# A change to a kernel

A Trainium2 kernel in Tile. Each change is traced through the code before it is run; then its result is given, and at the end why.

## The inputs

From the reference program:

~~~python
D_MODEL = 1024
BATCH = 1
SEQ = 512
DEPTH = 2
MEM_LEN = 256
BRANCH_WIDTH = D_MODEL // 2
N_BRANCH = 4
RWKV_HEAD_DIM = 64
RWKV_HEADS = BRANCH_WIDTH // RWKV_HEAD_DIM
RWKV_LORA = 64
RWKV_GN_EPS = 64e-5
MLA_NOPE = 64
MLA_ROPE = 32
MLA_V = 64
MLA_HEADS = BRANCH_WIDTH // MLA_V
MLA_Q_LORA = 3 * D_MODEL // 8
MLA_KV_LORA = D_MODEL // 4
ROPE_THETA = 10000.0
Q_BLOCK = 128
CONV_KERNEL = 31
XATTN_HEADS = 4
XATTN_HEAD_DIM = BRANCH_WIDTH // XATTN_HEADS
DEEPNORM_ALPHA = (2.0 * DEPTH) ** 0.25
DEEPNORM_BETA = (8.0 * DEPTH) ** -0.25
LN_EPS = 1e-5
RMS_EPS = 1e-6
MASK_VALUE = -1e30
RWKV_SHIFT_COLS = 3 * BRANCH_WIDTH + 2 * RWKV_LORA
SPLIT_SIZES = (
    RWKV_SHIFT_COLS, BRANCH_WIDTH,
    MLA_Q_LORA, MLA_KV_LORA, MLA_ROPE, BRANCH_WIDTH,
    2 * BRANCH_WIDTH, BRANCH_WIDTH,
    BRANCH_WIDTH, BRANCH_WIDTH,
    N_BRANCH * D_MODEL,
)
SPLIT_POINTS = tuple(int(s) for s in np.cumsum(SPLIT_SIZES)[:-1])
IN_COLS = int(sum(SPLIT_SIZES))
~~~

The reference program's inputs, by name, type and shape:

~~~text
x: float32 [1, 512, 1024]
mem: float32 [1, 256, 1024]
positions: int32 [1, 512]
w_in: float32 [2, 1024, 10016]
b_gate: float32 [2, 4, 1024]
rwkv_mu: float32 [2, 1664]
rwkv_w0: float32 [2, 512]
rwkv_w2: float32 [2, 64, 512]
rwkv_a0: float32 [2, 512]
rwkv_a2: float32 [2, 64, 512]
rwkv_k_k: float32 [2, 512]
rwkv_k_a: float32 [2, 512]
rwkv_r_k: float32 [2, 8, 64]
rwkv_lnx_g: float32 [2, 512]
rwkv_lnx_b: float32 [2, 512]
mla_q_norm: float32 [2, 384]
mla_w_uq: float32 [2, 384, 768]
mla_kv_norm: float32 [2, 256]
mla_w_ukv: float32 [2, 256, 1024]
conv_w: float32 [2, 31, 512]
conv_b: float32 [2, 512]
conv_ln_g: float32 [2, 512]
conv_ln_b: float32 [2, 512]
xattn_w_mem_kv: float32 [2, 1024, 1024]
w_o_branch: float32 [2, 4, 512, 1024]
w_out: float32 [2, 1024, 1024]
ln_g: float32 [2, 1024]
ln_b: float32 [2, 1024]
~~~

## The kernel

This version passes the check below. Parts that the changes do not touch are left out, as marked.

~~~python
import math
from contextlib import ExitStack
import numpy as np
import concourse.bass as bass
import concourse.tile as tile
from concourse import mybir
from concourse._compat import with_exitstack
F32 = mybir.dt.float32
F32R = mybir.dt.float32r
BF16 = mybir.dt.bfloat16
I32 = mybir.dt.int32
U8 = mybir.dt.uint8
# ... lines 13 to 15 left out
PSUM = bass.MemoryType.PSUM
# ... lines 17 to 43 left out
_CPARTS = [
    ("ident", 128), ("bones2", 2), ("rn", 8), ("mstr", 64),
    ("minc", 64), ("moff", 64), ("m16", 16), ("bm", 4), ("id2", 128),
# ... lines 47 to 54 left out
class Plan:
# ... lines 56 to 69 left out
        self.slots = {}
# ... lines 71 to 105 left out
    def _step(self, task):
# ... lines 107 to 113 left out
        if cond in ("pe", "small"):
            task[0] += self.lat("", "PE")
    def run(self, stream):
        blocked, over, last = None, False, 0.0
        while True:
# ... lines 119 to 127 left out
            due = min((x for x in self.tasks if not callable(x[2])),
                      key=lambda x: max(x[0], wait) if x[2] == "small" else x[0], default=None)
            at = due and (max(due[0], wait) if due[2] == "small" else due[0])
            if blocked == "pe" or callable(blocked) and blocked() or isinstance(blocked, float) and blocked <= now:
                blocked = None
            if due is not None and at <= now:
                self._step(due)
# ... lines 135 to 140 left out
            else:
                times = [due[0]] if due is not None else []
# ... lines 143 to 153 left out
    def due(self, *aps):
        self.t = max(self.t, *(self.done.get(a.tensor.name, (0.0, ""))[0] for a in aps))
# ... lines 156 to 161 left out
        self.plan, self.eng, self.key = plan, eng, key
# ... lines 163 to 189 left out
class Space:
    def __init__(self, plan, pool, bufs):
        self.plan, self.pool, self.bufs, self.live = plan, pool, bufs, 0
    def take(self, shape, name, n=1, how="pe"):
        while self.live > self.bufs - n:
            yield lambda: self.live <= self.bufs - n
        self.live += n
        ts = [self.tile(shape, F32, "ps", name + "x" * i) for i in range(n)]
        self.plan.due(*ts)
        yield how
        return ts
    def free(self, n=1):
        self.live -= n
    def tile(self, shape, dt, tag, name, bufs=None):
        t = self.pool.tile(shape, dt, tag=tag, name=name, **({} if bufs is None else {"bufs": bufs}))
# ... lines 205 to 207 left out
def trunk_kernel(ctx: ExitStack, tc: tile.TileContext, A, out, dbg=None):
    nc = tc.nc
    plan = Plan(tc.keep_in_program_order)
    V, S, G = Engine(plan, nc.vector, "DVE"), Engine(plan, nc.scalar, "ACT"), Engine(plan, nc.gpsimd, "POOL")
    def MM(o, lhsT, rhs, start, stop, four=False):
        n = 1
        for d in rhs.shape[1:]:
            n *= d
        k, m = lhsT.shape[0], lhsT.shape[-1]
        plan.shape(64 if k <= 64 else 128, 64 if m <= 64 else 128)
        if max(k, m) <= 64:
            c = max(0.42 * n + 1.0, 29.0) if four else max(0.83 * n + 12.0, 59.0)
        elif rhs.dtype != F32 or n < 16:
            c = max(0.4167 * n + 13.0, 109.0) * (2 if rhs.dtype == F32 else 1)
        elif m <= 64:
            c = 0.83 * n + 3.0
        else:
            c = 1.667 * n + 5.0
        plan.op("PE", c, _names(o), _names(lhsT, rhs))
        plan.keep(nc.tensor.matmul(o, lhsT, rhs, start=start, stop=stop))
# ... lines 228 to 238 left out
        return Space(plan, ctx.enter_context(tc.tile_pool(bufs=bufs, **k)), bufs)
    cp = pool(1, name="cp")
    xp = pool(8, name="xp")
    wp = pool(WH, name="wp")
# ... lines 243 to 246 left out
    pa = pool(2, name="pa", space=PSUM)
# ... lines 248 to 255 left out
        pg.bufs = bufs
# ... lines 257 to 259 left out
    def st(name, cols, bufs=8, dt=F32):
# ... lines 261 to 265 left out
    def cc(n):
        return cst[:, CCOL[n][0]:CCOL[n][1]]
    ident, bones2 = cc("ident"), cc("bones2")
    reset = cp.tile([128, 256], BF16, tag="reset", name="reset")
    G.memset(reset, 1.0)
    G.memset(reset[:, 0:256:64], 0.0)
    warm = pp.tile([128, 512], F32, tag="pp", name="warm")
    for i in range(18):
        MM(warm[:, 0:256], reset[:, 0:128], reset, start=True, stop=True)
# ... lines 275 to 279 left out
    G.memset(zero, 0.0)
    mhalf = cp.tile([128, 8], F32, tag="mhalf", name="mhalf")
    G.memset(mhalf, -0.5)
    tsh = cp.tile([128, 512], F32, tag="tsh", name="tsh")
    G.memset(tsh[:, 0:1], 0.0)
    hpads = [cp.tile([128, 542], F32, tag=f"hpad{i}", name=f"hpad{i}") for i in range(2)]
    for t in hpads:
        G.memset(t[:, 0:30], 0.0)
# ... lines 288 to 300 left out
    def params(l):
        prm = cp.tile([128, NP], F32, tag="prm", name=f"prm{l}", bufs=2)
        DMA(prm, A["prm"][l])
        plan.due(prm)
        yield
        h = prm[:, PCOL["w0"]:]
        V.tensor_scalar(out=h, in0=h, scalar1=0.5, scalar2=None, op0=ALU.mult)
        g = PCOL["cln_g"]
        hp = cp.tile([128, 8], F32, tag="hprm", name=f"hprm{l}", bufs=2)
        V.tensor_scalar(out=hp, in0=prm[:, g:g + 8], scalar1=0.5, scalar2=None, op0=ALU.mult)
        om = cp.tile([128, 17], F32, tag="om", name=f"om{l}", bufs=2)
        V.tensor_scalar(out=om[:, 0:13], in0=prm[:, 0:13], scalar1=-1.0, scalar2=1.0, op0=ALU.mult, op1=ALU.add)
        ka = PCOL["k_a"]
        V.tensor_scalar(out=om[:, 13:17], in0=prm[:, ka:ka + 4], scalar1=-1.0, scalar2=1.0, op0=ALU.mult, op1=ALU.add)
# ... lines 315 to 318 left out
    def rotary(pi, invf):
# ... lines 320 to 322 left out
        V.tensor_tensor(
            out=ang.rearrange("p (a b) -> p a b", a=4),
            in0=pf.unsqueeze(2).to_broadcast([128, 4, 16]),
            in1=invf.unsqueeze(1).to_broadcast([128, 4, 16]), op=ALU.mult)
        magic = 1.5 * 2.0 ** 23
        V.tensor_scalar(out=n, in0=ang, scalar1=1.0 / (2.0 * math.pi), scalar2=magic, op0=ALU.mult, op1=ALU.add)
        V.tensor_scalar(out=n, in0=n, scalar1=magic, scalar2=None, op0=ALU.subtract)
        rest = 2.0 * math.pi
        for p in (6.0, 0.28125, 15.0 / 8192.0, 27.0 / 2 ** 18, None):
            piece = rest if p is None else p
            rest -= piece
            V.scalar_tensor_tensor(out=ang, in0=n, scalar=-piece, in1=ang, op0=ALU.mult, op1=ALU.add)
            yield
        V.tensor_scalar(out=ang, in0=ang, scalar1=3.1415925, scalar2=-3.1415925, op0=ALU.min, op1=ALU.max)
        S.activation(sin.rearrange("p a b -> p (a b)"), ang, AF.Sin)
        V.scalar_tensor_tensor(out=n, in0=ang, scalar=-1.0, in1=ang, op0=ALU.mult, op1=ALU.max)
        V.tensor_scalar(out=n, in0=n, scalar1=-1.0, scalar2=math.pi / 2, op0=ALU.mult, op1=ALU.add)
# ... lines 340 to 344 left out
        V.tensor_tensor(out=dst_l, in0=src, in1=dst_h.bitcast(F32), op=ALU.subtract)
    wlive = {"raw": 0, "hl": {}}
    x0 = []
    def weights(name, src, parts, last=False):
        wlive["raw"] += 1
        cols = sum(parts)
        raw = wp.tile([128, 1024], F32, tag="wr", name=name, bufs=WR)[:, 0:cols]
# ... lines 352 to 361 left out
        def run():
            e = 0
            if last:
                for i, (w, c) in enumerate(zip(ws, parts)):
# ... lines 366 to 382 left out
        def half(i, c):
# ... lines 384 to 389 left out
        if name in ("w0", "w1"):
            for i, c in enumerate(parts):
                plan.spawn(half(i, c), plan.done[f"w0{i}" if first else raw.tensor.name][0])
# ... lines 393 to 401 left out
    def mm3(o, lh, ll, rh, rl, first, last):
        MM(o, lh, rl, start=first, stop=False)
        MM(o, lh, rh, start=False, stop=False)
        MM(o, ll, rh, start=False, stop=last)
# ... lines 406 to 412 left out
        ps = pp.tile([128, cols], F32, tag="pp", name="ps_" + name)
# ... lines 414 to 424 left out
    def wide(get, ps, lhs, wait=None):
# ... lines 426 to 451 left out
    def rstd_of(dst, src, scale, eps):
        n = src.shape[-1]
        if isinstance(scale, float):
            G.tensor_scalar(out=dst, in0=src, scalar1=scale, scalar2=eps, op0=ALU.mult, op1=ALU.add)
        else:
            G.tensor_tensor(out=dst, in0=src, in1=scale, op=ALU.mult)
            G.tensor_scalar(out=dst, in0=dst, scalar1=1.0, scalar2=eps, op0=ALU.mult, op1=ALU.add)
        G.tensor_tensor(out=dst, in0=dst, in1=mhalf[:, 0:n], op=ALU.pow)
    HALF = [slice(0, 64), slice(64, 128)]
# ... lines 461 to 469 left out
        return Space(plan, phase[0].enter_context(tc.tile_pool(name=name, bufs=1, reuse_waits="tile")), 1)
    def close_phase():
        phase[0].close()
    def memory_items(l):
        ms = []
        res = {}
        def load(pool):
# ... lines 477 to 483 left out
            for i, (h, lo) in enumerate(hl):
                plan.due(raws[i])
# ... lines 486 to 499 left out
        def values(get):
            if l:
                ps = yield from pg.take([128, 512], f"pmv{l}", 2)
            else:
                ps = [pp.tile([128, 512], F32, tag="pp", name=f"pmv0_{l}")]
                ps += yield from pa.take([128, 512], f"pmv1_{l}")
            yield from wide(get, ps, lambda k, b: [x[:, 128 * b:128 * b + 128] for x in ms[k]])
            def after():
# ... lines 508 to 511 left out
                if l == 0:
                    pa.free()
# ... lines 514 to 519 left out
    def layer_items(l):
        items = []
        L = {}
# ... lines 523 to 532 left out
        def ch_item(i, name, after, ready=None, picked=None):
# ... lines 534 to 542 left out
        def begin(get):
            if l == 0:
# ... lines 545 to 552 left out
                def splits():
                    for k in range(8):
                        plan.due(x0[k])
# ... lines 556 to 569 left out
        def begin_rwkv(get):
# ... lines 571 to 577 left out
            for h in range(2):
                for half in HALF:
                    DMA(raws[h][half], A["w2a2"][l, HALF[h]])
            def parts():
                for h in range(2):
                    plan.due(raws[h])
# ... lines 584 to 586 left out
        def mix(i, ps, dst):
            S.activation(tsh[:, 1:512], ps[:, 0:511], AF.Copy, scale=pr("mu", i))
            V.scalar_tensor_tensor(out=dst, in0=ps, scalar=PRM[l][2][:, i:i + 1], in1=tsh, op0=ALU.mult, op1=ALU.add)
        def wlal(ps):
# ... lines 591 to 593 left out
            for h in range(2):
                m = L["lora"][h][2]
                S.copy(m[HALF[h]], x[HALF[h]])
                V.tensor_tensor(out=m[HALF[1 - h]], in0=x[HALF[h]], in1=m.bitcast(F32)[HALF[h]], op=ALU.subtract)
        state = [None] * 4
        L["yr"] = [None] * 4
        L["units"] = L["chains"] = L["mids"] = L["subs"] = L["read"] = L["fronts"] = L["backs"] = L["ends"] = 0
        quads = [(cp, c2, h) for cp in range(2) for c2 in range(2) for h in range(2)]
        SUB = range(2)
        def chunks(ap):
            return ap.rearrange("p (a b) w -> p b a w", b=2)
        def by2(ap):
            return ap.rearrange("p (a b) w -> p a b w", a=2)
        def both(ap):
            return ap.rearrange("p s (c w) -> p (s c) w", w=64)
        def rwkv_unit(j0, hf, rkv):
            t = f"_{l}_{j0}_{hf}"
            un = j0 + hf
            cs = slice(256 * hf, 256 * hf + 256)
            rr, kr, vr = ([x[n][:, cs] for x in rkv] for n in "rkv")
            js = list(enumerate((j0, j0 + 1)))
            om = PRM[l][2]
            bm = cc("bm")
            def rk(tag, shape, name=None, dt=F32, bufs=1):
                return L["rp"].tile([128] + shape, dt, tag=tag, name=(name or tag) + t, bufs=bufs)
            yield lambda: L["mids"] == un
            th, ta = rk("s0", [2, 256], "th"), rk("s1", [2, 256], "ta")
            for s, j in js:
                z, = yield from pa.take([128, 2, 256], f"zw{s}" + t)
                for i, (h, lo, x) in enumerate(L["lora"]):
                    MM(z[:, i, :], h[:, 128 * j:128 * j + 128], x[:, cs], start=True, stop=False)
                    MM(z[:, i, :], lo[:, 128 * j:128 * j + 128], x[:, cs], start=False, stop=True)
# ... lines 626 to 628 left out
                pa.free()
            S.activation(th, th, AF.Copy, scale=KAPPA, bias=KAPPA)
            yield
            cum, kk, sq = rk("s2", [2, 256], "cum"), rk("s3", [2, 256], "kk"), rk("s5", [2, 256], "sq")
            for s, j in js:
                V.tensor_tensor_scan(out=cum[:, s], data0=reset, data1=th[:, s], initial=0.0, op0=ALU.mult, op1=ALU.add)
# ... lines 635 to 637 left out
            D = rk("M", [8, 65], "D")
            G.memset(D[:, :, 0:1], 1.0)
            S.activation(D[:, :, 1:65], both(cum), AF.Exp, scale=-1.0)
            dl = rk("dl", [8, 1], bufs=2)
            S.copy(dl, D[:, :, 64:65])
            E = rk("s0", [2, 256], "E")
            S.activation(E, cum, AF.Exp)
            bt, kt, w = rk("bt", [2, 256]), rk("kt", [2, 256]), rk("s4", [2, 256], "w")
            V.scalar_tensor_tensor(out=bt, in0=ta, scalar=1.0, in1=kk, op0=ALU.add, op1=ALU.mult)
# ... lines 647 to 650 left out
            AR = rk("AR", [2, 4, 2, 64])
            V.scalar_tensor_tensor(out=AR.rearrange("p s c m w -> p (s c) m w")[:, :, 0, :], in0=both(kk), scalar=-1.0, in1=D[:, :, 0:64], op0=ALU.mult, op1=ALU.mult)
            for s in SUB:
                V.tensor_tensor(out=AR[:, s, :, 1, :], in0=rr[s].rearrange("p (c w) -> p c w", c=4), in1=D[:, 4 * s:4 * s + 4, 1:65], op=ALU.mult)
            yield
            for s in SUB:
# ... lines 657 to 659 left out
            g0, g1 = yield from pg.take([128, 2, 512], "g" + t, 2, "small")
            for s in SUB:
                for cp, c2, h in quads:
                    c = 2 * cp + c2
                    MM(g0[HALF[c2], h, 128 * s + 64 * cp:128 * s + 64 * cp + 64], bt[HALF[h], s, 64 * c:64 * c + 64], AR[HALF[h], s, c, 0], start=True, stop=True, four=True)
            for s in SUB:
                for cp, c2, h in quads:
                    c = 2 * cp + c2
                    MM(g0[HALF[c2], h, 256 + 2 * s + cp:257 + 2 * s + cp], sq[HALF[h], s, 64 * c:64 * c + 64], bones2[HALF[h], h:h + 1], start=True, stop=True, four=True)
            gvs = [g1[:, :, 256 * s:256 * s + 256].rearrange("p h (a w) -> p h a w", a=2) for s in SUB]
            for s in SUB:
                for cp, c2, h in quads:
                    c = 2 * cp + c2
                    MM(gvs[s][HALF[c2], h, cp], kt[HALF[h], s, 64 * c:64 * c + 64], AR[HALF[h], s, c].rearrange("p m w -> p (m w)"), start=True, stop=True, four=True)
            yield
            s1, rn = st("s1" + t, 8), rk("rn", [2, 4], bufs=2)
# ... lines 676 to 679 left out
            M = rk("M", [8, 65]).rearrange("p c w -> p (c w)")[:, 0:512].rearrange("p (s c w) -> p s c w", s=2, c=4)
            gm = g0[:, :, 0:256].rearrange("p h (s c w) -> p s h c w", s=2, c=2)
            for cp in range(2):
                V.tensor_tensor(out=M.rearrange("p s (a b) w -> p s a b w", b=2)[:, :, :, cp], in0=gm[:, :, ::-1, 1] if cp else gm[:, :, :, 0],
                                in1=rn[:, :, cp:4:2].unsqueeze(3).to_broadcast([128, 2, 2, 64]), op=ALU.mult)
            pg.free()
            M8 = M.rearrange("p s c w -> p (s c) w")
            Mc = rk("zc", [8, 16], "Mc")
            V.tensor_scalar(out=Mc, in0=M8[:, :, 0:16], scalar1=bm[:, 0:1], scalar2=None, op0=ALU.mult)
            for b in range(1, 4):
                V.scalar_tensor_tensor(out=Mc, in0=M8[:, :, 16 * b:16 * b + 16], scalar=bm[:, b:b + 1], in1=Mc, op0=ALU.mult, op1=ALU.add)
            V.tensor_tensor(out=Mc, in0=Mc, in1=cc("m16").unsqueeze(1).to_broadcast([128, 8, 16]), op=ALU.mult)
            d1, d2 = scr[un % 2]
            W, ZT, tmp = L["blk"]
            zt = []
            def substitution():
                plan.due(Mc)
                yield
                DMA(d1.rearrange("(c p t) -> p c t", c=8, t=16), Mc)
                plan.due(d1)
# ... lines 700 to 702 left out
                plan.due(W)
                yield
                zz = ZT[:, 0]
                G.tensor_scalar(out=zz, in0=W, scalar1=1.0, scalar2=0.0, op0=ALU.mult, op1=ALU.add)
                G.memset(zz.rearrange("p a b -> p (a b)")[:, 0:256:17], 1.0)
                for q in range(1, 15):
                    n = 15 - q
                    o = tmp[:, 0:q * n].rearrange("p (a b) -> p a b", a=q)
                    G.tensor_tensor(out=o, in0=zz[:, 0:q, q:q + 1].to_broadcast([64, q, n]),
                                    in1=W[:, q:q + 1, q + 1:16].to_broadcast([64, q, n]), op=ALU.mult)
                    G.tensor_tensor(out=zz[:, 0:q, q + 1:16], in0=zz[:, 0:q, q + 1:16], in1=o, op=ALU.add)
                    if q % 2:
                        yield
                G.tensor_scalar(out=ZT[:, 1], in0=zz.rearrange("p a b -> p b a"), scalar1=1.0, scalar2=0.0, op0=ALU.mult, op1=ALU.add)
                plan.due(ZT)
                yield
                DMA(d2.rearrange("(z q e) -> q z e", z=2, q=64), ZT.rearrange("p z a b -> p z (a b)"))
                plan.due(d2)
# ... lines 721 to 725 left out
                for s in SUB:
                    for h in range(2):
                        DMA(zc[HALF[h], 4 * s:4 * s + 4], d4[s, h])
# ... lines 729 to 732 left out
            NQ = [rk(f"s{2 + s}", [4, 2, 64], f"NQ{s}") for s in SUB]
            mask = cst[:, CCOL["mstr"][0]:CCOL["minc"][1]]
            for s in SUB:
                yield "slack"
                V.tensor_tensor(out=NQ[s].rearrange("p (h a) m w -> p h a (m w)", h=2), in0=gvs[s],
                                in1=mask.unsqueeze(1).unsqueeze(1).to_broadcast([128, 2, 2, 128]), op=ALU.mult)
            pg.free()
            rbh, rbl = rk("s0", [2, 256], "rbh", F32R), rk("s1", [2, 256], "rbl", F32R)
# ... lines 741 to 745 left out
            V.tensor_tensor(out=M8, in0=M8, in1=cc("moff").unsqueeze(1).to_broadcast([128, 8, 64]), op=ALU.mult)
# ... lines 747 to 749 left out
            bo, = yield from pa.take([128, 512], "bo" + t)
            MM(bo, bones, rbl.rearrange("p s w -> p (s w)"), start=True, stop=False)
            MM(bo, bones, rbh.rearrange("p s w -> p (s w)"), start=False, stop=True)
# ... lines 753 to 758 left out
            pa.free()
            BP = [rk(f"s{s}", [4, 128], f"BP{s}") for s in SUB]
            def tokens(n, src, dst):
                ps, = yield from pa.take([128, 512], f"tk{n}" + t)
                for s in SUB:
                    for cp in range(2):
                        TR(ps[:, 256 * s + 128 * cp:256 * s + 128 * cp + 128], src[s][:, 128 * cp:128 * cp + 128])
                yield
                dst = dst()
                for s in SUB:
                    S.copy(by2(dst[s]), ps[:, 256 * s:256 * s + 256].rearrange("p (a h w) -> p h a w", a=2, h=2))
                pa.free()
                return dst
            def place(tag, name):
                x = rk(tag, [2, 4, 64], name)
                return [x[:, s] for s in SUB]
            yield from tokens(0, [bt[:, s] for s in SUB], lambda: [x[:, :, 0:64] for x in BP])
            bk1 = yield from tokens(1, [kt[:, s] for s in SUB], lambda: place("kt", "bk1"))
            yield lambda: L["subs"] > un and L["ends"] >= un - 1
            zc, tc_, zq = zt
            plan.due(zc, tc_, zq)
            yield
            T, Q, Zd = (rk(n, [2, 4, 64]) for n in "TQZ")
            V.tensor_tensor(out=T.rearrange("p s c (b t) -> p (s c) b t", b=4), in0=tc_.unsqueeze(2).to_broadcast([128, 8, 4, 16]),
                            in1=bm.unsqueeze(1).unsqueeze(3).to_broadcast([128, 8, 4, 16]), op=ALU.mult)
            for x, src in ((Zd, zc), (Q, zq)):
                for b in range(4):
                    S.activation(x.rearrange("p s c (b t) -> p (s c) b t", b=4)[:, :, b], src, AF.Copy, scale=bm[:, b:b + 1])
            yield
            L["fronts"] += 1
            x0, y0 = yield from pg.take([128, 2, 512], "x0" + t, 2, "small")
            x0, y0 = (x.rearrange("p c (q s a w) -> p q s c a w", q=2, s=2, a=2) for x in (x0, y0))
            for q, a, b in ((0, M, T), (1, T, M)):
                for s in SUB:
                    for cp, c2, h in quads:
                        MM(x0[HALF[h], q, s, c2, cp], a[HALF[c2], s, 2 * h + cp], b[HALF[c2], s, 2 * h + cp], start=True, stop=True, four=True)
            one = [ident[half, half] for half in HALF]
            for s in SUB:
                for cp, c2, h in quads:
                    c = 2 * cp + c2
                    MM(y0[HALF[c2], 0, s, h, cp], bt[HALF[h], s, 64 * c:64 * c + 64], AR[HALF[h], s, c, 1], start=True, stop=True, four=True)
                for cp, c2, h in quads:
                    MM(y0[HALF[h ^ cp], 1, s, h, c2], AR[HALF[h], s, 2 * cp + c2, 0], one[h], start=True, stop=True, four=True)
            yield
            P, PT = rk("T", [2, 4, 64], "P"), rk("PT", [2, 4, 64])
            for x, q in ((P, 0), (PT, 1)):
                for c2, copy in ((0, S.copy), (1, V.tensor_copy)):
                    copy(x.rearrange("p s (a b) w -> p b s a w", b=2)[:, c2], x0[:, q, :, c2])
            pg.free()
            def others():
                yield
                for s in SUB:
                    V.tensor_tensor(out=by2(BP[s])[:, :, :, 64:128], in0=y0[:, 0, s],
                                    in1=cc("minc").unsqueeze(1).unsqueeze(1).to_broadcast([128, 2, 2, 64]), op=ALU.mult)
                for s in SUB:
                    S.copy(by2(RA[s])[:, :, :, 64:128], y0[:, 1, s].rearrange("p h c w -> p c h w"))
                pg.free()
                vt.extend((yield from tokens(2, vr, lambda: place("bt", "vt"))))
            vt = []
            RA = [rk(f"s{4 + s}", [4, 128], f"RA{s}") for s in SUB]
            L["read"] += hf
            plan.spawn(others())
            yield
            x1, = yield from pg.take([128, 2, 512], "x1" + t, 1, "small")
            x1 = x1.rearrange("p h (q s w) -> p q s h w", q=2, s=2)
            for q, a, b in ((0, P, Zd), (1, PT, P)):
                for s in SUB:
                    for cp, c2, h in quads:
                        MM(x1[HALF[c2], q, s, h, 64 * cp:64 * cp + 64], a[HALF[h], s, 2 * cp + c2], b[HALF[h], s, 2 * cp + c2], start=True, stop=True, four=True)
            yield
            PP, QQ = rk("T", [2, 4, 64], "PP"), rk("PT", [2, 4, 64], "QQ")
            hw = "p s (h a) w -> p s h (a w)"
            V.tensor_tensor(out=QQ.rearrange(hw, h=2), in0=x1[:, 0], in1=Q.rearrange(hw, h=2), op=ALU.add)
            V.tensor_tensor(out=PP.rearrange(hw, h=2), in0=x1[:, 1], in1=cc("id2").unsqueeze(1).unsqueeze(1).to_broadcast([128, 2, 2, 128]), op=ALU.add)
            pg.free()
            yield
            yield lambda: vt
            x2, = yield from pg.take([128, 2, 512], "x2" + t, 1, "small")
            x2 = x2.rearrange("p c (q s a w) -> p q s c a w", q=2, s=2, a=2)
            for s in SUB:
                for cp, c2, h in quads:
                    MM(x2[HALF[h], 0, s, c2, cp], PP[HALF[c2], s, 2 * h + cp], QQ[HALF[c2], s, 2 * h + cp], start=True, stop=True, four=True)
            for s in SUB:
                for cp, c2, h in quads:
# ... lines 843 to 848 stand in the diff
                for s in SUB:
                    copy(by2(RA[s])[:, c2, :, 0:64], x2[:, 1, s, c2])
            pg.free()
            yield
            va, = yield from pg.take([128, 2, 512], "va" + t, 1, "small")
            va = va.rearrange("p h (s a w) -> p s h a w", s=2, a=2)
            for s in SUB:
                for cp, c2, h in quads:
                    MM(va[HALF[c2], s, h ^ cp, cp], Z[HALF[h ^ cp], s, 2 * cp + c2], RA[s][HALF[h ^ cp], 2 * c2 + h], start=True, stop=True, four=True)
            yield
            VA = [rk(f"s{4 + s}", [4, 128], f"VA{s}") for s in SUB]
            for s in SUB:
                V.tensor_tensor(out=by2(VA[s]), in0=va[:, s], in1=rn[:, s].rearrange("p (h a) -> p h a", h=2).unsqueeze(3).to_broadcast([128, 2, 2, 128]), op=ALU.mult)
            pg.free()
            yield
            yield lambda: L["chains"] == un
            gbs = yield from pg.take([128, 2, 512], "gb" + t, 2, "small")
            gb, hh, y0 = ([x[:, :, a:b].rearrange("p c (a w) -> p c a w", a=2) for x in gbs] for a, b in ((0, 256), (256, 384), (384, 512)))
            for s in SUB:
                for cp, c2, h in quads:
                    MM(gb[s][HALF[h], c2, cp], VA[s][HALF[c2], 2 * (h ^ cp) + cp, 64:128], BP[s][HALF[c2], 2 * h + cp], start=True, stop=True, four=True)
                for cp in range(2):
                    for first in (True, False):
                        for c2 in range(2):
                            for h in range(2):
                                e = 2 * h + cp
                                x, y = (bk1[s][:, e], vt[s][:, e]) if first else (BP[s][:, e, 0:64], VA[s][:, 2 * (h ^ cp) + cp, 0:64])
                                MM(hh[s][HALF[h], c2, cp], x[HALF[c2]], y[HALF[c2]], start=first, stop=not first, four=True)
                for h in range(2):
                    for first in (True, False):
                        for cp in range(2):
                            for c2 in range(2):
                                e = 2 * h + cp
# ... lines 882 to 891 stand in the diff
            pg.free(2)
            L["mids"] += 1
            yield lambda: L["chains"] == un and (un == 3 or L["fronts"] > un + 1)
            states = [[zero, zero] if hf == 0 else [state[j] for s, j in js]]
            for c in range(4):
                e = 2 * (c % 2) + c // 2
# ... lines 898 to 906 stand in the diff
                    for s in SUB:
                        V.scalar_tensor_tensor(out=s1[:, s], in0=ps[:, s], scalar=dl[:, 4 * s + c], in1=H[:, s, e], op0=ALU.mult, op1=ALU.add)
                    pa.free()
                    states.append([s1[:, s] for s in SUB])
# ... lines 911 to 917 stand in the diff
                for cp, c2, h in quads:
                    MM(yp[HALF[c2 ^ cp], s, h, c2], B[HALF[h], s, 2 * c2 + cp], states[2 * cp + c2][s][HALF[h]], start=True, stop=True, four=True)
            yield
            yb = rk("T", [2, 4, 64], "yb")
            for s in SUB:
                V.tensor_tensor(out=chunks(yb[:, s]), in0=yp[:, s], in1=chunks(Y0[:, s]), op=ALU.add)
            pg.free()
            L["chains"] += 1
            yield
            bs, mv = rk("gs", [48]), rk("gm", [16])
            y8 = yb.rearrange("p s e w -> p (s e) w")
            for e in range(8):
                if e % 2 == 0 and un < 3:
                    yield "slack"
                V.bn_stats(bs[:, 6 * e:6 * e + 6], y8[:, e])
            if un < 3:
                yield "slack"
            for e in range(8):
                V.bn_aggr(mv[:, 2 * e:2 * e + 2], bs[:, 6 * e:6 * e + 6])
            rs = st("gr" + t, 8)
            rstd_of(rs, mv.rearrange("p (e s) -> p e s", s=2)[:, :, 1], 1.0, GN_EPS)
            yield
            mr = st("mr" + t, 8)
            V.scalar_tensor_tensor(out=mr, in0=mv.rearrange("p (e s) -> p e s", s=2)[:, :, 0], scalar=-1.0, in1=rs, op0=ALU.mult, op1=ALU.mult)
            yield
            for e in range(8):
                S.activation(y8[:, e], y8[:, e], AF.Identity, scale=rs[:, e:e + 1], bias=mr[:, e:e + 1])
            ps, = yield from pa.take([128, 512], "ty" + t)
            plan.due(yb)
            yield "pe"
            for a in range(4):
                TR(ps[:, 128 * a:128 * a + 128], y8[:, 2 * a:2 * a + 2].rearrange("p e w -> p (e w)"))
            L["ends"] += 1
            yield
            for s, j in js:
                if un < 3:
                    yield "slack"
                for a in range(2):
                    src = ps[:, 256 * s + 128 * a:256 * s + 128 * a + 128].rearrange("p (c w) -> p c w", c=2)
                    o = rr[s].rearrange("p (b a w) -> p b a w", b=2, a=2)[:, :, a]
                    if a:
                        src = src[:, ::-1]
                    V.scalar_tensor_tensor(out=o, in0=src, scalar=pr("lnx_g", j), in1=o, op0=ALU.mult, op1=ALU.add)
            pa.free()
            yield
            L["units"] += 1
            if L["units"] == 4:
                close_phase()
                banks(4)
                L["rwkv"] = True
        def room():
            return min(adds[0:8]) > 0
        rkv = [{} for _ in range(4)]
        def rkv_items(j):
            def take(n, i):
                def after(ps):
                    d = u(f"{n}{j}" + t_)
                    mix(4 * i + j, ps, d)
                    rkv[j][n] = d
                    if n == "v" and j % 2:
                        for hf in range(2):
                            plan.spawn(rwkv_unit(j - 1, hf, rkv[j - 1:j + 1]))
                return after
            for i, n in enumerate("rkv"):
                ch_item(4 * i + j, f"{n}{j}", take(n, i), lambda: "lora" in L and (j < 2 or L["read"] or room()))
        cacc = [None] * 4
        L["vals"] = L["glus"] = 0
        L["nacc"], L["taps"] = 0, [0] * 4
        yconv = []
        def taps(i, hpad):
            a = u(f"cacc{i}" + t_)
            V.tensor_scalar(out=a, in0=hpad[:, 0:512], scalar1=hp("conv_w", 31 * i), scalar2=pr("conv_b", i), op0=ALU.mult, op1=ALU.add)
            yield
            for k in range(1, 31):
                V.scalar_tensor_tensor(out=a, in0=hpad[:, k:k + 512], scalar=hp("conv_w", 31 * i + k), in1=a, op0=ALU.mult, op1=ALU.add)
                L["taps"][i] = k
                yield "slack"
            cacc[i] = a
            L["nacc"] += 1
            if L["nacc"] == 4:
                yield from conv_norm()
        def conv_norm():
            ntok = []
            yield lambda: added[3] == 8
            for tb in range(4):
                ps, = yield from pa.take([128, 512], f"ct{tb}" + t_)
# ... lines 1004 to 1008 left out
                pa.free()
# ... lines 1010 to 1014 left out
                plan.due(rs)
# ... lines 1016 to 1020 left out
            for i in range(4):
                ps, = yield from pa.take([128, 512], f"cb{i}" + t_)
                plan.due(*ntok)
# ... lines 1024 to 1029 left out
                pa.free()
                S.activation(t, z, AF.Tanh, scale=0.5)
                V.scalar_tensor_tensor(out=z, in0=t, scalar=1.0, in1=z, op0=ALU.add, op1=ALU.mult)
                yconv.append(z)
                yield
        def conv_items(i):
# ... lines 1036 to 1040 left out
            def val(ps):
                hpad = hpads[i % 2]
                V.scalar_tensor_tensor(out=hpad[:, 30:542], in0=d["t"], scalar=1.0, in1=ps, op0=ALU.add, op1=ALU.mult)
# ... lines 1044 to 1056 left out
        def xhead(h, q):
# ... lines 1058 to 1060 left out
            for tp in range(2):
                ps, = yield from pa.take([128, 2, 256], f"xs{h}{tp}" + t_)
                P = u(f"xP{h}{tp}" + t_)
# ... lines 1064 to 1069 left out
                pa.free()
                Ps.append(P)
                yield
            PT = []
            for mb in range(2):
                ps, = yield from pa.take([128, 512], f"xt{h}{mb}" + t_)
                plan.due(*Ps)
# ... lines 1077 to 1082 left out
                pa.free()
                PT.append(p)
            yield
            ps, = yield from pa.take([128, 512], f"xo{h}" + t_)
            for mb in range(2):
                mm3(ps, *(x[:, 128 * h:128 * h + 128] for x in vm[mb]), *PT[mb], mb == 0, mb == 1)
# ... lines 1089 to 1091 left out
            pa.free()
# ... lines 1093 to 1101 left out
        def m(name, cols, tag, bufs, p=128, dt=F32):
            return L["mp"].tile([p, cols], dt, tag=tag, name=name, bufs=bufs)
        def rope(x1, x2, ts, bc):
# ... lines 1105 to 1107 left out
            V.tensor_tensor(out=x2, in0=ts[2], in1=ts[3], op=ALU.add)
        def lat_item(nb):
            def run(get):
                if nb == l:
                    ps = yield from pg.take([128, 336], f"pl{nb}" + t_, 4)
                else:
                    if nb == 0:
                        yield lambda: turned[0] == 8
                    ps = yield from pa.take([128, 336], f"pl{nb}" + t_, 2)
                    ps = [pp.tile([128, 336], F32, tag="pp", name=f"pl{nb}{i}" + t_) for i in range(2)] + ps
                for k in range(8):
                    h, lo = yield from get()
                    yield from part(X[l], k)
                    if l == nb == k == 0:
                        for a, b in ((0, h), (1, h), (0, lo)):
                            for tb in range(4):
                                MM(ps[tb], X[l][k][a][:, 128 * tb:128 * tb + 128], b, start=a == 0 and b is h, stop=False)
# ... lines 1125 to 1140 left out
                for tb in range(4):
# ... lines 1142 to 1149 left out
                    elif tb > 1:
                        pa.free()
# ... lines 1152 to 1156 left out
        def key_rotary():
            kpe, ts = L["kpe"], u("rk" + t_, 256)
# ... lines 1159 to 1161 left out
            ps, = yield from pa.take([128, 512], "kr" + t_)
            plan.due(kpe)
# ... lines 1164 to 1169 left out
            pa.free()
            plan.due(*kr)
# ... lines 1172 to 1177 left out
        def latents():
# ... lines 1179 to 1185 left out
            rstd_of(rsl, ssl, cc("rn"), RMS_EPS)
            plan.due(rsl)
# ... lines 1188 to 1192 left out
            for i in range(5):
                src, k = (latq, i) if i < 3 else (latk, i - 3)
                g = pr("q_norm", k) if i < 3 else pr("kv_norm", k)
                ps, = yield from pa.take([128, 512], f"lt{i}" + t_)
                plan.due(*src)
# ... lines 1198 to 1204 left out
                pa.free()
# ... lines 1206 to 1209 left out
        def token_blocks(get, ks, name, cols, after):
            w = []
            for tb in range(4):
# ... lines 1213 to 1216 left out
                for i, k in enumerate(ks):
# ... lines 1218 to 1240 left out
        def query_rotary(qp):
            for tp in range(2):
# ... lines 1243 to 1246 left out
                rope(q4[:, :, :, 0:16], q4[:, :, :, 16:32], ts,
                     lambda f: f[:, 2 * tp:2 * tp + 2, :].unsqueeze(2).to_broadcast([128, 2, 8, 16]))
                yield
            for g in range(2):
                ps, = yield from pa.take([128, 512], f"qr{g}" + t_)
                plan.due(*qp)
# ... lines 1253 to 1258 left out
                pa.free()
                qpe.append(t)
        def pair_item(hh):
            def run(get):
# ... lines 1263 to 1273 left out
                for w, ks, T, n, s in ((wq, range(3), qT, "q", MSCALE), (wk, range(3, 5), kT, "k", 1.0)):
                    ps = pp.tile([128, 512], F32, tag="pp", name=f"p{n}{hh}" + t_)
                    for i, k in enumerate(ks):
# ... lines 1277 to 1280 left out
                    plan.spawn(heads(T, ps, n, s, there))
# ... lines 1282 to 1284 left out
        def heads(T, ps, n, s, there):
# ... lines 1286 to 1289 left out
            plan.due(*parts)
            yield
            for i, x in enumerate(parts):
                for h in range(2):
                    y = T[h][i]
                    DMA(y[0:64].bitcast(F32), x[HALF[h]].bitcast(F32), f"{n}{i}{h}" + y.tensor.name)
                    there.append(f"{n}{i}{h}" + y.tensor.name)
        def pair(hh, qT, kT, there):
            yield lambda: L["turn"] == hh and len(there) == 8
            mo, = yield from pg.take([128, 512], f"mo{hh}" + t_)
# ... lines 1300 to 1310 left out
        def mla_block(hh, h, i, T, mo, two, done):
# ... lines 1312 to 1314 left out
            ps, = yield from pg.take([128, n], "ms" + q)
            mm3(ps, *(x[:, dg] for x in T[0]), *(x[:, 0:n] for x in T[1]), True, False)
            MM(ps[:, dg], idb, causal, start=False, stop=True)
            yield
            P = m("mP" + q, 512, "mP", 3)[:, 0:n]
# ... lines 1320 to 1328 left out
            ps, = yield from pg.take([128, n], "mt" + q)
# ... lines 1330 to 1343 left out
            yield "small"
            for b in range(4):
                for kb in range(b + 1):
                    for half in range(2):
                        e = (0, 128, 0, 384)[b] + 128 * kb
                        MM(mo[HALF[half], 128 * b:128 * b + 128], vtok[kb][:, 128 * hh + 64 * half:128 * hh + 64 * half + 64],
                           two[half, b // 2][:, e:e + 128], start=kb == 0, stop=kb == b)
# ... lines 1351 to 1363 left out
        def gate_items(n, base, name, ready, ys, res, op):
            for i in range(4):
                def after(ps, i=i):
# ... lines 1367 to 1369 left out
                    V.scalar_tensor_tensor(out=g, in0=t, scalar=1.0, in1=ps, op0=ALU.add, op1=ALU.mult)
                    def fin():
# ... lines 1372 to 1377 left out
                        plan.due(y)
# ... lines 1379 to 1389 left out
        def merge_items(n, ys):
            for d2 in range(4):
# ... lines 1392 to 1397 left out
                def run(get, d2=d2):
                    wo, ts = [], []
                    for b in range(2):
# ... lines 1401 to 1417 left out
                        if merged[d] is None:
                            mg = u(f"merged{d}" + t_)
                            merged[d] = mg
                            V.scalar_tensor_tensor(out=mg, in0=t, scalar=1.0, in1=ps, op0=ALU.add, op1=ALU.mult)
                        else:
                            mt = sp.tile([128, 512], F32, tag="mt", bufs=1, name=f"mt{n}{d}" + t_)
                            V.scalar_tensor_tensor(out=mt, in0=t, scalar=1.0, in1=ps, op0=ALU.add, op1=ALU.mult)
                            V.tensor_tensor(out=merged[d], in0=merged[d], in1=mt, op=ALU.add)
# ... lines 1426 to 1435 left out
        def half(i, y, g):
            V.scalar_tensor_tensor(out=y, in0=y, scalar=0.5, in1=g, op0=ALU.mult, op1=ALU.mult)
        def bias(i, y, g):
            V.scalar_tensor_tensor(out=y, in0=y, scalar=pr("lnx_b", i), in1=g, op0=ALU.add, op1=ALU.mult)
        Y = [[None] * 4 for _ in range(4)]
        E = {}
        def end_items():
# ... lines 1443 to 1449 left out
            def opening():
# ... lines 1451 to 1460 left out
                def affine(ll):
                    res = []
                    for n in ("ln_g", "ln_b"):
                        for i in range(2):
                            b = ep.tile([128, 512], F32, tag=f"{n}{i}{ll}", name=f"{n}{i}_{ll}" + t_)
                            DMA(b, A[n][ll, 512 * i:512 * i + 512].unsqueeze(0).to_broadcast([128, 512]))
# ... lines 1467 to 1471 left out
                if l:
                    ab = yield from affine(l - 1)
                    def residual():
                        for i in range(zn):
                            for tb in range(4):
# ... lines 1477 to 1480 left out
                                V.tensor_tensor(out=z, in0=z, in1=b, op=ALU.add)
# ... lines 1482 to 1521 left out
            def out_after(tb, ps, col):
                w = min(ps.shape[1], zw)
                for c in range(col, col + ps.shape[1], w):
# ... lines 1525 to 1528 left out
                    V.tensor_tensor(out=zs, in0=zs, in1=ps[:, c - col:c - col + w], op=ALU.add)
# ... lines 1530 to 1539 left out
            def out_item(half):
# ... lines 1541 to 1544 left out
                def run(get):
                    ps = yield from pg.take([128, 512], f"pz{half}" + t_, 4)
                    yield from wide(get, ps, lambda k, tb: [x[:, 128 * tb:128 * tb + 128] for x in merged[k]], there)
                    def after():
                        for tb in range(4):
                            yield from out_after(tb, ps[tb], 512 * half)
# ... lines 1551 to 1553 left out
                item([(A["w_out"][l, half, i], (512, 512)) for i in range(4)], run)
# ... lines 1555 to 1569 left out
            def norm(tb):
# ... lines 1571 to 1578 left out
                if last:
# ... lines 1580 to 1582 left out
                    plan.due(rs)
# ... lines 1584 to 1586 left out
                if last:
                    ways = [(i, slice(0, zw), "V" if i < near else "G" if i == 3 else "AV") for i in (3, 0, 1, 2)]
                    if tb == 3:
                        ways = [(3, slice(128, 256), "G"), *ways[1:], (3, slice(0, 128), "V2")]
                    for i, c, way in sorted(ways, key=lambda x: x[0] * (-1 if tb < 2 else 1)):
                        if way in ("G", "AV"):
                            S.activation(z[tb][i][:, c], z[tb][i][:, c], AF.Identity, scale=rs, bias=nb)
                    for i, c, way in ways:
# ... lines 1595 to 1597 left out
                        if way[0] == "V":
                            V.scalar_tensor_tensor(out=y, in0=y, scalar=rs, in1=b, op0=ALU.mult, op1=ALU.add)
                        else:
                            eng = G if way == "G" else V
                            eng.tensor_tensor(out=y, in0=y, in1=g, op=ALU.mult)
                            eng.tensor_tensor(out=y, in0=y, in1=b, op=ALU.add)
                        if tb < 3 or way != "G":
# ... lines 1605 to 1618 left out
            def features(k, zs):
                ps, = yield from pa.take([128, 512], f"xT{k}" + t_)
                plan.due(*zs)
# ... lines 1622 to 1629 left out
                pa.free()
# ... lines 1631 to 1671 left out
        gate_items(2, CH_CG, "cg", lambda i: len(yconv) > i, yconv, Y[2], half)
# ... lines 1673 to 1678 left out
    def stream(items):
        items, todo, held, runs = list(items), [], [], []
        count, look = [0], [3]
        def pick():
            for n, (blocks, run, ready, _, _) in enumerate(items):
# ... lines 1684 to 1689 left out
            for n, (blocks, run, ready, _, soon) in enumerate(items):
# ... lines 1691 to 1729 left out
    plan.run(stream([it for l in range(LAYERS) for it in layer_items(l)]))
# ... lines 1731 to 1734 left out
def _chan(a):
    return a.reshape(-1, 128).T
def _constants():
    c = {}
    r = np.arange(64)
    c["ident"] = np.eye(128, dtype=np.float32)
    bones = np.kron(np.eye(2, dtype=np.float32), np.ones((64, 64), np.float32))
    c["bones2"] = np.kron(np.eye(2, dtype=np.float32), np.ones((64, 1), np.float32))
# ... lines 1743 to 1749 left out
    c["id2"] = np.tile(np.eye(64, dtype=np.float32), (2, 2))
# ... lines 1751 to 1755 left out
def layout(x, mem, positions, w_in, b_gate, rwkv_mu, rwkv_w0, rwkv_w2, rwkv_a0, rwkv_a2, rwkv_k_k, rwkv_k_a,
           rwkv_r_k, rwkv_lnx_g, rwkv_lnx_b, mla_q_norm, mla_w_uq, mla_kv_norm, mla_w_ukv, conv_w, conv_b,
           conv_ln_g, conv_ln_b, xattn_w_mem_kv, w_o_branch, w_out, ln_g, ln_b):
    L = LAYERS
    a = {}
    a["xT"] = _pk(x[0].T)
    a["xtok"] = x[0].reshape(4, 128, DM).transpose(1, 0, 2)
    a["memT"] = _pk(mem[0].T).reshape(128, 2048)
    a["pos"] = positions[0].reshape(4, 128).T
# ... lines 1765 to 1789 left out
    for l in range(L):
        p = {
# ... lines 1792 to 1796 left out
            "conv_w": conv_w[l].T.reshape(4, 128, 31).transpose(1, 0, 2).reshape(128, 124),
# ... lines 1798 to 1803 left out
def kernel(**inputs):
# ... lines 1805 to 1808 left out
    aps = {n: nc.dram_tensor(f"in_{n}_dram", a.shape, mybir.dt.from_np(a.dtype), kind="ExternalInput").ap()
# ... lines 1810 to 1815 left out
~~~

## The check

Each version is built for the chip and then run in the instruction-level simulator with its race detector on. The run must end, and the outputs must be finite and agree with the reference within bounds. A version can fail by a data race, a semaphore race, a deadlock, NaN or inf, wrong values, a read of memory that it has not written, or a refusal by the build. The simulator fills memory that was never written with NaN and refuses most reads of bytes that still belong to an earlier tile. Tile gives a tile its slot at its first write; tiles of one tag take their slots in the order in which the code first writes them, while other ready work may be reordered; a deadlock over slots is found when the kernel is built.

## Change 1, to the kernel above

~~~diff
--- before.py
+++ after.py
@@ -843,6 +843,12 @@
                     MM(x2[HALF[h ^ cp], 1, s, c2, h], NQ[s][HALF[c2], 2 * h + cp, 0], vt[s][HALF[c2], 2 * h + cp], start=True, stop=True, four=True)
             L["backs"] += 1
             yield
+            diag = [rk("Q", [2, 4, 64], "Gd0").rearrange("p s c w -> p (s c w)"), rk("M", [8, 65], "Gd1").rearrange("p c w -> p (c w)")[:, 0:512]] if un == 3 else None
+            if diag:
+                diag = [x.rearrange("p (c w) -> p c w", c=4) for x in diag]
+                for x in diag:
+                    for i in range(2):
+                        G.memset(x[HALF[i], :, 64 - 64 * i:128 - 64 * i], 0.0)
             Z = rk("Z", [2, 4, 64], "Zi")
             for c2, copy in ((0, S.copy), (1, V.tensor_copy)):
                 copy(Z.rearrange("p s (a b) w -> p b s a w", b=2)[:, c2], x2[:, 0, :, c2])
@@ -882,10 +888,15 @@
                                 x, y = (NQ[s][:, e, 1], vt[s][:, e]) if first else (BP[s][:, e, 64:128], VA[s][:, 2 * (h ^ cp) + cp, 0:64])
                                 MM(y0[s][HALF[c2 ^ cp], c2, h], x[HALF[c2]], y[HALF[c2]], start=first, stop=not first, four=True)
             yield
-            Gs, H, B, Y0 = (rk(tag, [2, 4, 64], n) for tag, n in ((n, n) for n in ("Gs", "H", "B", "Y0")))
+            Gs = None if diag else rk("Gs", [2, 4, 64])
+            H, B, Y0 = (rk(n, [2, 4, 64]) for n in ("H", "B", "Y0"))
             for s in SUB:
                 V.tensor_tensor(out=by2(H[:, s]), in0=hh[s], in1=chunks(dl[:, 4 * s:4 * s + 4]).to_broadcast([128, 2, 2, 64]), op=ALU.mult)
-                V.tensor_tensor(out=by2(Gs[:, s]), in0=gb[s][:, :, :, 0:64], in1=cc("id2")[:, 0:64].unsqueeze(1).unsqueeze(1).to_broadcast([128, 2, 2, 64]), op=ALU.add)
+                eye = cc("id2")[:, 0:64].unsqueeze(1).unsqueeze(1).to_broadcast([128, 2, 2, 64])
+                for i in range(2) if diag else ():
+                    V.tensor_tensor(out=by2(diag[s][HALF[i], :, 64 * i:64 * i + 64]), in0=gb[s][HALF[i], :, :, 0:64], in1=eye[HALF[i]], op=ALU.add)
+                if not diag:
+                    V.tensor_tensor(out=by2(Gs[:, s]), in0=gb[s][:, :, :, 0:64], in1=eye, op=ALU.add)
                 S.copy(by2(Y0[:, s]), y0[s])
             for s in SUB:
                 V.tensor_tensor(out=by2(B[:, s]), in0=gb[s][:, :, :, 64:128], in1=chunks(AR[:, s, :, 1, :]), op=ALU.add)
@@ -898,9 +909,14 @@
                 if hf == 0 and c == 0:
                     states.append([H[:, s, 0] for s in SUB])
                 elif hf == 0 or c < 3:
-                    ps, = yield from pa.take([128, 2, 64], f"w{c}" + t, 1, "small")
+                    ps, = yield from pa.take([128, 2, 64], f"w{c}" + t, 1, "pe" if diag else "small")
+                    if diag:
+                        plan.due(*(x for s in SUB for x in (diag[s], states[c][s])))
+                        yield "pe"
                     for s in SUB:
-                        for half in HALF:
+                        if diag:
+                            MM(ps[:, s], diag[s][:, e], states[c][s], start=True, stop=True)
+                        for half in () if diag else HALF:
                             MM(ps[half, s], Gs[half, s, e], states[c][s][half], start=True, stop=True)
                     yield
                     s1 = rk("S", [2, 64], f"S{c}", bufs=4)
@@ -911,7 +927,7 @@
                     yield
             for s, j in js:
                 state[j] = states[-1][s]
-            yield lambda: un == 3 or L["backs"] > un + 1
+            yield lambda: L["ends"] >= un if un == 3 else L["backs"] > un + 1
             ps, = yield from pg.take([128, 2, 512], "yb" + t, 1, "small")
             yp = ps[:, :, 0:256].rearrange("p h (s a w) -> p s h a w", s=2, a=2)
             for s in SUB:
~~~

### Trace

1. Hunks in order.
 - Hunk a: in unit 3 only, two tiles, "Gd0" under tag "Q" and "Gd1" under tag "M", are viewed as [128,4,128], and GpSimd zeroes part of each.
 - Hunk b: tag "Gs" is allocated only when `diag` is None. H, B and Y0 keep their tags. The Gs add becomes two 64-partition VectorE adds per s in unit 3.
 - Hunk c: the state-update matmul takes K=128, M=128 from `diag[s][:, e]`. `take` gets "pe", and `plan.due` plus `yield "pe"` are added.
 - Hunk d: unit 3's wait before "yb" becomes `L["ends"] >= un`, where it was always true.

2. Shapes of hunk a. "Q" is [128,2,4,64], so `p (s c w)` has 512 columns. "M" is [8,65], 520 columns, cut to 0:512. Both then split as c=4, w=128. With i=0 the memset covers partitions 0-63, columns 64:128 of every block; with i=1 it covers partitions 64-127, columns 0:64. These are the two off-diagonal blocks. Both sizes equal the existing sizes of their tags, so no space is added. GpSimd writes SBUF only, which is legal.

3. Do live bytes still sit in tag "Q"? Q is filled by `S.activation(...)` from zq, and its printed reader is `V.tensor_tensor(out=QQ..., in1=Q...)`. That line comes before the x2 matmuls, and the memset comes after them. Unit 3 is the last to write the tag: a unit starts at `L["mids"] == un`, and mids rises only after the gb stage, so units 0 to 2 have written their Q already. The old Q's accessors all precede the new tile's first write, so its release cannot wait on the new tile.

4. The same question for tag "M". The sequence in a unit is D, then M, now Gd1. D is read by the AR, cum and dl lines near the start; M is last read by the x0 matmuls `((0, M, T), (1, T, M))`. The spawned `others()` uses BP, RA, y0 and vr but not M. `substitution()` uses Mc, W and ZT, among others, but not M, in its printed lines. Lines 741 to 749 are partly left out, but they stand before the x0 matmuls. No later unit writes "M" in this phase; `close_phase()` runs at `L["units"] == 4`.

5. Hunk b, diagonal blocks. `diag[s][HALF[i], :, 64i:64i+64]` is [64,4,64], and `by2` makes it [64,2,2,64]. `gb[s]` is [128,2,2,128] over (c2, cp, w), so `gb[s][HALF[i], :, :, 0:64]` is [64,2,2,64], and `eye[HALF[i]]` has that shape too. For i=1, output, PSUM input and constant all start at partition 64. There is one PSUM tensor input and one SBUF input, so neither the Trainium skill's rule of at most one PSUM tensor input to VectorE nor its hazard of two SBUF inputs in different quadrants is touched.

6. Is any element of `diag` read unwritten? Per block, the 64x64 quarters (top left, bottom right) come from VectorE and the other two from GpSimd: 4 blocks x 4 quarters, all covered for s=0 (Gd0) and s=1 (Gd1). Columns 512:520 of Gd1 are outside the view. The two writers are disjoint, and the matmul's read of the tile depends on both through Tile's tracking.

7. Values. The old form: `MM(ps[half, s], Gs[half, s, e], states[c][s][half])`, so row m of half i sums k over half i. The new form sums all 128 k, but `diag[k, m]` is 0 when k and m lie in different halves, and equals gb + eye otherwise. Index e is 2*c2+cp in by2 order, and the loop uses `e = 2 * (c % 2) + c // 2`: c=0 gives 0, c=1 gives 2, c=2 gives 1. This matches the former Gs[:, s, e]. A NaN in the other half would spread through a zero, but the states are full tiles of finite values.

8. Trips of the loop. Unit 3 has hf=1, so `states` starts as `[state[j] for s, j in js]`. c=0,1,2 append s1, giving four entries; c=3 is skipped by `c < 3`. The read `states[2 * cp + c2]` reaches index 3. Each `states[c][s]` is an AP with 64 columns, so out is `ps[:, s]` [128,64], 128 fp32 columns in the tile. Both groups have start and stop in one matmul, so a second start's bit clearing harms no open partial sum.

9. Python details. `for half in () if diag else HALF` and `for i in range(2) if diag else ()` parse as intended. Rebinding `x`, `i` and `half` affects no printed closure of the unit: `others` takes y0, BP, RA, vr and vt. `plan.due` accepts APs through `a.tensor.name`, and the pair `plan.due(...)`, `yield "pe"` already stands before the "ty" transposes. MM's cost with m=128, n=64, F32 falls in the last branch.

10. For units 0 to 2, `rk("Gs", [2, 4, 64])` uses name or tag, so tag and name are as before, and the adds are the same.

11. Could hunk d hang? Unit 3 waits for ends to reach 3, so unit 2 must pass its transposes. Unit 2 had to see `L["backs"] > 3`, and unit 3 raises backs before its gb stage. Unit 3 gets past `L["chains"] == un` only after unit 2 did `L["chains"] += 1`, which follows its "yb" take and free. What remains for unit 2 is slack yields, bn_stats, bn_aggr, `rstd_of`, the `mr` line, activations, one `pa.take`, a `yield "pe"` and transposes. At its wait unit 3 holds no pg tile (`pg.free(2)`) and no pa tile (`pa.free()` each trip). So nothing needed by unit 2 is held. How the planner serves "slack" is left out, but no printed condition ties it to unit 3.

12. Tag "T" order. Unit 2's yb is first written after unit 3's PP was read (backs), and read by unit 2's transposes. Unit 3's yb now comes after `L["ends"] >= 3`, so those reads are already in the program before the reuse. The new gate removes a possible circular slot wait.

13. Added GpSimd memsets sit before Z in unit 3; that unit's substitution is already past (`L["subs"] > un`), and nothing earlier waits on a later GpSimd instruction here.

14. Weighing: the riskiest new access is the reuse of tag "M" for Gd1 while old readers may be in flight; the x0 matmul line preceding the memset, with no later writer, closes it. The next is the ends gate, closed by chains and the freed pools. No fault is found, so a pass is forecast; the residue is the planner's hidden lines.

Verdict before the run: it passes the check (chance of passing: 90 in 100).

### Result

The version passed the check.

## Why change 1 passed

A near version deadlocked:

~~~text
DeadlockException: Deadlock detected!
Tile w94_6968 (needed by I-6969, InstDMACopy from kernel.py::237) is waiting for a slot of tag 'wr' of pool 'wp' (bufs=2); all of that tag's slots are held by w92_6753, w93_6903.
Tile yb_0_2_0_6745 (needed by I-6746, InstTensorTensor from kernel.py::188) is waiting for a slot of tag 'T' of pool 'rp0' (bufs=1); all of that tag's slots are held by Gd0_0_2_1_6684.
If the tiles on a line above must be live at the same time, raise bufs= for their tag or give some of them another tag.
  line 1827, in kernel: with tile.TileContext(nc) as tc:
~~~

From that version to this one:

~~~diff
--- before.py
+++ after.py
@@ -844,6 +844,7 @@
             L["backs"] += 1
             yield
-            diag = [rk(n, [4, 128], f"Gd{s}") for s, n in enumerate(("T", "PT"))] if un == 3 else None
+            diag = [rk("Q", [2, 4, 64], "Gd0").rearrange("p s c w -> p (s c w)"), rk("M", [8, 65], "Gd1").rearrange("p c w -> p (c w)")[:, 0:512]] if un == 3 else None
             if diag:
+                diag = [x.rearrange("p (c w) -> p c w", c=4) for x in diag]
                 for x in diag:
                     for i in range(2):
@@ -927,5 +928,5 @@
             for s, j in js:
                 state[j] = states[-1][s]
-            yield lambda: un == 3 or L["backs"] > un + 1
+            yield lambda: L["ends"] >= un if un == 3 else L["backs"] > un + 1
             ps, = yield from pg.take([128, 2, 512], "yb" + t, 1, "small")
             yp = ps[:, :, 0:256].rearrange("p h (s a w) -> p s h a w", s=2, a=2)
~~~

The weakest place is the slot of a one-buffer tag shared by units 2 and 3. In the near version `Gd0` took tag `"T"`. Unit 3 zeroes it right after `L["backs"] += 1`, and that count is what releases unit 2 at `L["backs"] > un + 1`, so unit 2's `yb`, also tag `"T"`, is first written after it. The message names this pair: `yb_0_2_0_6745` waits for a slot held by `Gd0_0_2_1_6684`. `Gd0` cannot be released: its diagonal adds and `w{c}` matmuls come in the code only after unit 3's `yield lambda: L["chains"] == un`, which needs unit 2's `L["chains"] += 1`, placed after that `yb`, and `Plan(tc.keep_in_program_order)` keeps those adds behind the `yb` add on VectorE. The `wr` line is likely downstream.

Here the tiles use `rk("Q", ...)` and `rk("M", [8, 65], ...)`. Units 0 to 2 wrote those tags before unit 3 started at `L["mids"] == un`, and nothing printed writes them after `Gd0` and `Gd1`. The rule, from the message and code: with `bufs=1`, no later write of a tag may be needed for the slot holder's remaining accesses.

The gate `L["ends"] >= un` puts unit 2's transposes before unit 3's `yb`, the next `"T"` writer. Whether the version passes without it is not run.

On a chip. No chip run of this version is shown, and a pass in the simulator leaves that open.

The trace in hindsight. Step 3 decided it, with "Unit 3 is the last to write the tag"; step 4 does the same for `"M"`. Step 4 has a slip: "D is read by the AR, cum and dl lines". The line `S.activation(D[:, :, 1:65], both(cum), AF.Exp, scale=-1.0)` reads `cum` and writes `D`; the printed readers of `D` are the `dl` and `AR` lines. The conclusion stands. Step 12 recounts correctly: unit 2 needs `backs` above 3, unit 3 needs `ends` of at least 3. Step 13's "nothing earlier waits on a later GpSimd instruction here" quotes no line. Step 4 sets aside partly unseen lines by their position, and step 11 rests on the unprinted handling of `"slack"`; the pass settles for the checker that neither hangs.

To carry over. When a tile in overlapping units borrows a one-buffer tag, check whether another unit first writes that tag after the borrower's first write, and whether the borrower's remaining accesses depend on that unit going on.
